# A change to a kernel

A Trainium2 kernel in raw Bass. Each change is traced through the code before it is run; then its result is given, and at the end why.

## The inputs

From the reference program:

~~~python
D_MODEL = 1024
BATCH = 1
SEQ = 512
DEPTH = 1
D_MIX = 2 * D_MODEL
D_POOL = D_MIX // 2
D_MLSTM = D_MIX - D_POOL
POOL_WINDOWS = (2, 4, 8, 16)
N_POOL_GROUPS = len(POOL_WINDOWS)
POOL_GROUP_DIM = D_POOL // N_POOL_GROUPS
N_HEADS = 4
HEAD_DIM = D_MLSTM // N_HEADS
QKV_BLOCK = 4
N_QKV_BLOCKS = D_MLSTM // QKV_BLOCK
CONV_WIDTH = 5
CHUNK = 128
N_DIRS = 2
EPS = 1e-6
NEG_INF = -1e30
DEPTH_2 = 2
N_MIXERS = 2
HEAD_DIM_2 = 64
ROPE_THETA = 10000.0
NORM_EPS = 1e-6
NSA_HEADS = 16
NSA_KV_HEADS = 4
CMP_LEN = 32
CMP_STRIDE = 16
CMP_HIDDEN = 256
SLC_LEN = 64
SLC_TOPK = 16
WIN_LEN = 512
FORCE_BONUS = 1e4
SLC_Q_CHUNK = 16
NSA_IN_DIM = NSA_HEADS * HEAD_DIM_2 + 6 * NSA_KV_HEADS * HEAD_DIM_2 + 3 * NSA_HEADS
SWA_HEADS = 16
SWA_KV_HEADS = 2
SWA_WINDOW = 128
SWA_IN_DIM = SWA_HEADS * HEAD_DIM_2 + 2 * SWA_KV_HEADS * HEAD_DIM_2
Q_BLOCK = 128
D_FF = 2816
CONV_WIDTH_2 = 3
N_A = (DEPTH_2 + 1) // 2
N_B = DEPTH_2 // 2
_drawn_inputs = setup_inputs
def setup_inputs(seed=0):
    out = dict(first_inputs(seed))
    for name, value in second_inputs(seed + 1).items():
        if name != "x":
            out[name + "_2"] = value
    return out
def setup_inputs(seed=0):
    import zlib
    import numpy as np
    out = dict(_drawn_inputs(seed))
    spreads = {}
    factors = {'conv_b': 3.187,
     'nsa_cmp_pe_2': 6.799,
     'nsa_gate_b_2': 3.787,
     'swa_b_qkv_2': 2.982,
     'swa_sinks_2': 59.28,
     'swa_b_o_2': 23.921,
     'ffn_conv_b_2': 3.977,
     'norm_mix_2': 6.056,
     'norm_ffn_2': 2.712,
     'norm_final_2': 7.768}
    for name, (base, spread) in spreads.items():
        noise = np.random.default_rng([zlib.crc32(name.encode()), seed]).standard_normal(out[name].shape)
        drawn = base * np.exp(spread * noise) if base else spread * noise
        out[name] = __import__('jax').numpy.asarray(drawn.astype(out[name].dtype))
    for name, factor in factors.items():
        out[name] = (out[name] * factor).astype(out[name].dtype)
    return out
~~~

## The kernel

This version passes the check below. Parts that the changes do not touch are left out, as marked.

~~~python
from contextlib import ExitStack
import numpy as np
import concourse.bass as bass
from concourse import mybir
F32 = mybir.dt.float32
F32R = mybir.dt.float32r
BF16 = mybir.dt.bfloat16
ALU = mybir.AluOpType
ACT = mybir.ActivationFunctionType
AX = mybir.AxisListType
P = 128
S = 512
NT = S // P
D = 1024
KT = D // P
EPS = 1e-6
HEADS = 4
HD = 256
# ... lines 19 to 22 left out
HQ = 16
DH = 64
NG = 4
CMP = 31
CP = 32
CLEN = 32
FF = 2816
FT = FF // P
FTAPS = 3
RAW = 4
SPL = 2
STAGES = [("in", 32), ("wo_pool", 8), ("wo_m", 8), ("nsa", 21), ("nsa_o", 8), ("gu0", 2 * FT),
          ("down0", FT), ("swa", 10), ("swa_o", 8), ("gu1", 2 * FT), ("down1", FT)]
W0, T0, _w, _t = {}, {}, 0, 0
for _name, _n in STAGES:
    W0[_name], T0[_name] = _w, _t
# ... lines 39 to 46 left out
    _x += _n
# ... lines 48 to 60 stand in the diff
    def __init__(self, eng, sem):
        self.eng, self.sem, self.n, self.off = eng, sem, 0, 0
    def mark(self, ins):
        ins.then_inc(self.sem, 1)
        self.n += 1
        return self.n
    def wait(self, n=None):
        self.eng.wait_ge(self.sem, self.off + (self.n if n is None else n))
def build(nc, a):
    with ExitStack() as ctx:
        def sb(name, shape, dt=F32):
            return ctx.enter_context(nc.sbuf_tensor("sb_" + name, shape, dt))
        def sem(name):
            return ctx.enter_context(nc.semaphore(name))
        R = sb("resid", [P, KT, S])
        XH = sb("x_hi", [P, KT, S], F32R)
        XL = sb("x_lo", [P, KT, S], F32R)
        raw = sb("raw", [P, RAW, KT, P])
        WH = sb("w_hi", [P, SPL, KT, P], F32R)
        WL = sb("w_lo", [P, SPL, KT, P], F32R)
        cols = sb("cols", [P, NCOL])
        rows = sb("rows", [P, NROW])
        ident = sb("ident", [P, P])
# ... lines 84 to 90 stand in the diff
        NA = 30712
        arena = sb("arena", [P, NA])
        def col(name, k=0):
            return cols[:, COLS[name] + k:COLS[name] + k + 1]
        def carve(at, *shape):
            n = int(np.prod(shape))
            v = arena[:, at:at + n]
            if len(shape) == 2:
                v = v.rearrange("p (a b) -> p a b", b=shape[1])
            if len(shape) == 3:
                v = v.rearrange("p (a b c) -> p a b c", b=shape[1], c=shape[2])
            if len(shape) == 4:
                v = v.rearrange("p (a b c d) -> p a b c d", b=shape[1], c=shape[2], d=shape[3])
            return v
        o_u, o_mz, o_c, o_q, o_k, o_v = 0, 4128, 8224, 12320, 16416, 20512
# ... lines 106 to 108 left out
        H = carve(o_u, NT, 1024)
# ... lines 110 to 115 left out
        poolw = carve(o_v, 16, P)
# ... lines 117 to 124 left out
        ACOL = carve(o_nm + S, 8, DH)
# ... lines 126 to 132 stand in the diff
        SQ, RMS = carve(0, 2, S), carve(1024, S)
# ... lines 134 to 136 left out
        QN = carve(o + 2048, KT, S)
# ... lines 138 to 157 stand in the diff
        CV = carve(o + 12292, 2, S)
# ... lines 159 to 165 stand in the diff
        ske = small[:, 28:36].rearrange("p (a b) -> p a b", b=2)
        rec = small[:, 36:44].rearrange("p (a b) -> p a b", b=2)
        nsk = small[:, 44:60]
        cst = small[:, 60:108].rearrange("p (a b) -> p a b", b=16)
        bn6 = small[:, 108:114]
        zero = sb("zero", [P, KT])[:, :]
        mv = sb("mv", [P, 16, 2])
# ... lines 173 to 179 stand in the diff
        tile_split = sem("tile_split")
        tile_used = sem("tile_used")
        freed = sem("freed")
        xh_ready, xl_ready = sem("xh_ready"), sem("xl_ready")
        sq_ready, sq_sum, rms_ready, std_ready = sem("sq_ready"), sem("sq_sum"), sem("rms_ready"), sem("std_ready")
        rstd_ready = sem("rstd_ready")
# ... lines 186 to 193 left out
        q_mm, q_out, vt_mm, vt_out, gate_mm, g16 = (sem(x) for x in ("q_mm", "q_out", "vt_mm", "vt_out", "gate_mm", "g16"))
        g_placed, f_rest, nm_ready, fm_ready, emt_ready, cols_mm, acol_ready = (
            sem(x) for x in ("g_placed", "f_rest", "nm_ready", "fm_ready", "emt_ready", "cols_mm", "acol_ready"))
        a_ready = sem("a_ready")
        m_bc, s_mm1, wd_ready, w_exp, p_ready, num_mm, num_out = (
# ... lines 199 to 206 stand in the diff
        cs_mm, cs_arg, cs_exp, cs_norm, cs_t, cs_tout, cs_o, cs_out = (
            sem(x) for x in ("cs_mm", "cs_arg", "cs_exp", "cs_norm", "cs_t", "cs_tout", "cs_o", "cs_out"))
        s_mm, nmax, p_exp, pt_mm, pt_d, pt_a, o_mm, o_done = (
            sem(x) for x in ("s_mm", "nmax", "p_exp", "pt_mm", "pt_d", "pt_a", "o_mm", "o_done"))
        oa_mm = sem("oa_mm")
        qb_raw, qb_ready = sem("qb_raw"), sem("qb_ready")
# ... lines 213 to 215 left out
        def psum(bank, n=S):
            return PS[:, bank, 0:n]
        def xst(name):
            return X0[name]
# ... lines 220 to 226 stand in the diff
                sp.dma_start(raw[:, s], a["w"][bass.ds(4 * it + s, 1)].rearrange("o p k m -> (o p) k m")
# ... lines 228 to 258 left out
                split(NW // RAW, s)
# ... lines 260 to 266 stand in the diff
                act.dma_start(dst, a[name]).then_inc(consts_in, 16)
            def norm(q, ready, gain=None, x=None, used=0):
                for k in range(KT):
                    act.wait_ge(*ready(k))
                    if 8 * q + k >= 2:
                        act.wait_ge(sq_sum, 8 * q + k - 1)
                    nc.scalar.activation(SQ[:, k % 2], R[:, k], ACT.Square).then_inc(sq_ready, 1)
                    if gain:
                        if used and k == 0:
                            act.wait_ge(tile_used, used)
# ... lines 277 to 284 stand in the diff
            for j in range(KT):
                act.wait_ge(freed, 16 + j + 1)
                nc.scalar.activation(SZ[:, j], SZ[:, j], ACT.Silu).then_inc(sz_ready, 1)
            for j in range(KT):
                act.wait_ge(freed, 24 + j + 1)
# ... lines 290 to 337 left out
            for k in range(KT):
                act.wait_ge(ym_ready, k + 1)
                nc.scalar.copy(XH[:, k], MZ[:, k]).then_inc(xh_ready, 1)
            act.wait_ge(xl_ready, X0["wo_m"] + KT)
            for dst, name in ((cs, "cos"), (sn, "sin"), (CW1[0], "cmp_w1k"), (CW1[1], "cmp_w1v"), (CW2, "cmp_w2")):
# ... lines 343 to 366 stand in the diff
                def exps(v):
# ... lines 368 to 374 left out
                    nc.scalar.activation(PE_[:, v % 2, 0, 0:n], PS[:, 2 + 2 * (v % 2), 0:n], ACT.Exp,
                                         bias=nmr[:, v % 4, 0:1])
                    nc.scalar.activation(PE_[:, v % 2, 1, 0:n], PS[:, 3 + 2 * (v % 2), 0:n], ACT.Exp,
                                         bias=nmr[:, v % 4, 1:2]).then_inc(p_exp, 1)
# ... lines 379 to 412 left out
            act.wait_ge(mid_ready, FT)
            act.wait_ge(tile_used, W0["swa"])
# ... lines 415 to 425 stand in the diff
            ffn(1)
            norm(6, lambda k: (down_added, KT + k + 1))
        @block.vector
        def _(dve):
            step = Steps(dve, dve_step)
            def norm(q, x=None, gain=None):
                if gain:
                    for k in range(KT):
                        dve.wait_ge(xh_ready, X0[x] + k + 1)
                        nc.vector.scalar_tensor_tensor(XL[:, k], R[:, k], col(gain, k), XH[:, k].bitcast(F32),
                                                       ALU.mult, ALU.subtract).then_inc(xl_ready, 1)
                if q == 2:
                    dve.wait_ge(normed, KT)
                dve.wait_ge(sq_sum, 8 * (q + 1))
                nc.vector.tensor_scalar(RMS, psum(7), 1.0 / D, EPS, ALU.mult, ALU.add).then_inc(rms_ready, 1)
                dve.wait_ge(std_ready, q + 1)
                nc.vector.reciprocal(rstd[:], RMS).then_inc(rstd_ready, 1)
                dve.wait_ge(rstd_ready, q + 1)
            def product(stage, j):
                dve.wait_ge(tile_used, W0[stage] + j + 1)
                return (T0[stage] + j) % 2
# ... lines 447 to 449 left out
            def add_residual(stage, bias=None):
                for k in range(KT):
# ... lines 452 to 456 left out
                    ins.then_inc(freed, 1)
            def norm_in_place(gain, n0):
# ... lines 459 to 472 stand in the diff
                step.mark(nc.vector.memset(p, 0.0))
            step.wait()
            for j in range(KT):
                b = product("in", j)
                nc.vector.tensor_tensor(U[:, j, UPAD:UPAD + S], psum(b), rstd[:], ALU.mult).then_inc(freed, 1)
# ... lines 478 to 609 left out
            add_residual("wo_m")
# ... lines 611 to 617 stand in the diff
            for kv in range(2):
                step.mark(nc.vector.memset(XB[kv], 0.0))
# ... lines 620 to 625 stand in the diff
            def rotary(src, c_, s_, out, scale, signal, first=None):
                if ropes[0]:
                    dve.wait_ge(rope_in, ropes[0])
# ... lines 629 to 658 left out
                nc.vector.tensor_tensor(VC[:, j], psum(product("nsa", 2 + j)), rstd[:], ALU.mult).then_inc(freed, 1)
# ... lines 660 to 662 left out
            dve.wait_ge(freed, t0 + 4)
            compression_input(0, KC)
            for n in range(4):
                rotary(psum(product("nsa", 8 + n)), csr, snr, QN[:, n], float(DH) ** -0.5, freed, t0 + 9 + n)
# ... lines 667 to 735 stand in the diff
                    n = P * min(i + 1, 2) if swa else P * (i + 1)
                    dve.wait_ge(s_mm, v + 1)
                    b = 2 + 2 * (v % 2)
                    s_ = PS[:, b:b + 2, 0:n]
# ... lines 740 to 749 left out
                def evac(v):
# ... lines 751 to 755 left out
                    nc.vector.tensor_copy(PT_[:, v % 2, 0, 0:n], psum(6, n)).then_inc(pt_d, 1)
# ... lines 757 to 763 stand in the diff
                        step.wait()
# ... lines 765 to 799 left out
            def ffn(layer):
# ... lines 801 to 831 left out
                for k in range(KT):
# ... lines 833 to 836 left out
                    nc.vector.tensor_tensor(R[:, k], psum(k), R[:, k], ALU.add).then_inc(down_added, 1)
            attention(NSA_UNITS, 0, False)
            attention_out("nsa_o", 0)
            add_residual("nsa_o")
# ... lines 841 to 862 stand in the diff
            norm(5, "gu1", "g_ffn1")
# ... lines 864 to 867 left out
        def _(pe):
            mm = nc.tensor.matmul
            def norm(q):
# ... lines 871 to 877 stand in the diff
                    pe.wait_ge(freed, t - 1)
            def channel_major(stage, j, n, xname=None):
                w, t = W0[stage] + j, T0[stage] + j
                x = X0[xname or stage]
                wait_bank(t)
                pe.wait_ge(tile_split, w + 1)
                s = w % SPL
                for k in range(KT):
                    if j == 0:
                        pe.wait_ge(xh_ready, x + k + 1)
                        pe.wait_ge(xl_ready, x + k + 1)
                    out = psum(t % 2)
                    mm(out, WH[:, s, k], XH[:, k], start=(k == 0), stop=False)
# ... lines 891 to 919 stand in the diff
                if j >= 2:
# ... lines 921 to 994 left out
            for j in range(KT):
                if j >= 2:
                    pe.wait_ge(ym_ready, j - 1)
                for i in range(NT):
                    ins = nc.tensor.transpose(PS[:, 2 + j % 2, P * i:P * (i + 1)], H[:, i, P * j:P * (j + 1)], ident[:])
# ... lines 1000 to 1059 stand in the diff
                    return (range(max(i - 1, 0), i + 1) if swa else range(i + 1))
                def score(v):
                    c, m, i = units[v - v0]
                    js = keys(i)
# ... lines 1064 to 1067 left out
                    for hh in range(2):
                        half = slice(DH * hh, DH * hh + DH)
# ... lines 1070 to 1075 left out
                def turn(v):
# ... lines 1077 to 1081 left out
                    for hh in range(2):
                        for n in range(len(keys(i))):
                            ins = nc.tensor.transpose(PS[:, 6 + hh, P * n:P * (n + 1)], PE_[:, v % 2, hh, P * n:P * (n + 1)],
                                                      ident[:])
# ... lines 1086 to 1092 stand in the diff
                        pe.wait_ge(o_done, v - 1)
# ... lines 1094 to 1101 stand in the diff
                score(v0 + 1)
# ... lines 1103 to 1118 left out
            def ffn(layer):
# ... lines 1120 to 1135 left out
                for f in range(FT):
# ... lines 1137 to 1146 left out
                    ins.then_inc(tile_used, 1)
            attention(NSA_UNITS, 0, False)
            attention_out("nsa_o", 0, len(NSA_UNITS))
            linear("nsa_o")
# ... lines 1151 to 1162 stand in the diff
            linear("swa_o")
# ... lines 1164 to 1174 left out
def _constants():
    r, c = np.arange(P)[:, None], np.arange(P)[None, :]
    low = np.float32(-1e30)
    masks = np.stack([np.where(m, np.float32(0), low) for m in (c >= r, c <= r, c > r)], 1)
# ... lines 1179 to 1185 stand in the diff
        counts.append(np.minimum(pos + w - 1 - left, S - 1) - np.maximum(pos - left, 0) + 1)
# ... lines 1187 to 1203 left out
def _layout(i):
# ... lines 1205 to 1212 left out
    kv = lambda n: nw[:, HQ * DH + 256 * n:HQ * DH + 256 * (n + 1)]
    gates = np.zeros((D, P), np.float32)
# ... lines 1215 to 1221 stand in the diff
    for n in range(2):
# ... lines 1223 to 1233 left out
    for name, v in (("g_in", f["norm_in_g"][0]), ("g_out", f["norm_out_g"]), ("pool_scale", f["pool_scale"][0]),
                    ("conv_w", f["conv_w"][0]), ("conv_b", f["conv_b"][0]), ("mh", f["mh_norm_w"][0]),
# ... lines 1236 to 1241 stand in the diff
    c[0:16, COLS["b_gates"]] = f["b_gates"][0].reshape(16)
# ... lines 1243 to 1249 stand in the diff
    maps = np.stack([f[n][0].reshape(KT, P, 4) for n in ("w_q", "w_k", "w_v")])
# ... lines 1251 to 1270 left out
~~~

## The check

Each version is built for the chip and then run in the instruction-level simulator with its race detector on. The run must end, and the outputs must be finite and agree with the reference within bounds. A version can fail by a data race, a semaphore race, a deadlock, NaN or inf, wrong values, a read of memory that it has not written, or a refusal by the build. The simulator fills memory that was never written with NaN and refuses most reads of bytes that still belong to an earlier tile.

## Change 1, to the kernel above

~~~diff
--- before.py
+++ after.py
@@ -48,13 +48,12 @@
 COLS, _c = {}, 0
 for _name, _n in [("g_in", 8), ("g_out", 8), ("pool_scale", 8), ("conv_w", 40), ("conv_b", 8), ("mh", 8),
                   ("skip", 8), ("b_gates", 1), ("g_mix0", 8), ("g_mix1", 8), ("g_ffn0", 8), ("g_ffn1", 8),
-                  ("g_fin", 8), ("b_q", 8), ("b_k", 1), ("b_o", 8), ("fcw0", 3 * FT), ("fcw1", 3 * FT),
+                  ("g_fin", 8), ("b_q", 8), ("b_k", 1), ("b_v", 1), ("b_o", 8), ("fcw0", 3 * FT), ("fcw1", 3 * FT),
                   ("fcb0", FT), ("fcb1", FT), ("pe_k", 32), ("pe_v", 32)]:
     COLS[_name] = _c
     _c += _n
 NCOL = _c
-ROWS = {"gate_b": (0, 48), "b_v": (48, 128), "sinks": (176, 16)}
-NROW = 192
+NROW = 64
 NSA_UNITS = [(c, m, i) for c in range(8) for m in range(2) for i in range(NT)]
 SWA_UNITS = [(c, 0, i) for c in range(8) for i in range(NT)]
 class Steps:
@@ -84,7 +83,7 @@
         ones = sb("ones", [P, P])
         identb = sb("identb", [P, P], BF16)
         masks = sb("masks", [P, 3, P], BF16)
-        cmask = sb("cmask", [P, NT, CP], BF16)
+        cmask = sb("cmask", [P, NT, P], BF16)
         rstd = sb("rstd", [P, S])
         small = sb("small", [P, 160])
         PS = ctx.enter_context(nc.psum_tensor("ps", [P, 8, S], F32))
@@ -126,7 +125,7 @@
         wqkv = carve(o_c, 3, KT, 4)
         bdm = carve(o_c + 96, 32)
         place_w = carve(o_nm, P)
-        masks32, cmask32 = carve(o_q, 3, P), carve(o_q + 384, NT, CP)
+        masks32, cmask32 = carve(o_q, 3, P), carve(o_q + 384, NT, P)
         G16 = carve(o_u, S)
         gr = [carve(o_u + S * (i + 1), S) for i in range(6)]
         one5 = carve(o_u + S * 7, S)
@@ -138,20 +137,25 @@
         KC, VC = carve(o + 6144, 2, S), carve(o + 7168, 2, S)
         KS, KW = carve(o + 8192, 2, S), carve(o + 9216, 2, S)
         VS, VW = carve(o + 10240, NT, NG, 65), carve(o + 11280, NT, NG, 65)
-        CW1 = [carve(o + 12320 + 4096 * i, 16, 2 * P) for i in range(2)]
-        OA = carve(o + 12320, NT, 8, 2, DH)
-        XB = [carve(o + 20512 + 2048 * i, 16, NG, CP) for i in range(2)]
-        PE_ = carve(o + 20512, 2, 2, S)
-        PT_ = carve(o + 20512 + 2048, 2, 2, S)
-        o2 = o + 24608
+        VN = 96
+        v_rows = [arena[:, o + 10240 + 1040 * m:o + 10240 + 1040 * (m + 1) + VN - 65] for m in range(2)]
+        v_pad = arena[:, o + 12320:o + 12352]
+        o1 = o + 12352
+        CW1 = [carve(o1 + 4096 * i, 16, 2 * P) for i in range(2)]
+        OA = carve(o1, NT, 8, 2, DH)
+        XB = [carve(o1 + 8192 + 2048 * i, 16, NG, CP) for i in range(2)]
+        PE_ = carve(o1 + 8192, 2, 2, S)
+        PT_ = carve(o1 + 10240, 2, 2, S)
+        o2 = o1 + 12288
         CW2 = carve(o2, 2, 2, P)
         HID = [carve(o2 + 512 + 256 * i, 2, NG, CP) for i in range(2)]
-        HIDR = carve(o2 + 1024, 2 * NG, 4, CP)
-        KCC = carve(o2 + 2048, NG, CP)
-        BDV = carve(o2 + 2176, NG, 4, DH)
+        HIDR = carve(o2 + 1024, NG, 2, 2 * CP)
+        BDK = carve(o2 + 1536, 2, P)
+        BDV = carve(o2 + 1792, 2, 4, DH)
         TS, TM = carve(o2 + 3200, S), carve(o2 + 3712, S)
         GT = carve(o2 + 4224, NT, 48)
-        SX, PTC = carve(o + 20512, HQ, CP), carve(o + 22560, NG, P)
+        SX = [carve(o1 + 8192 + 512 * i, HQ, CP) for i in range(2)]
+        PTC = [carve(o1 + 10240 + 512 * i, 4, P) for i in range(2)]
         assert o2 + 4416 <= NA
         MID = carve(o, FT, S)
         AP_ = carve(o + 11264, 2, S + 2)
@@ -159,7 +163,6 @@
         SA = carve(o + 13316, 2, S)
         TU = carve(o + 14340, 2, S)
         TB = KW
-        rcol = small[:, 0:4]
         nmx = small[:, 4:12].rearrange("p (a b) -> p a b", b=2)
         nmr = small[:, 12:20].rearrange("p (a b) -> p a b", b=2)
         esk = small[:, 20:28].rearrange("p (a b) -> p a b", b=2)
@@ -173,7 +176,8 @@
         rv = sb("rv", [P, 16])
         dn = sb("dn", [P, 4])
         consts_in = sem("consts_in")
-        x_in = sem("x_in")
+        x_in = [sem(f"x_in{k}") for k in range(KT)]
+        cols_in = sem("cols_in")
         raw_in = [sem(f"raw_in{i}") for i in range(RAW)]
         zero_set = sem("zero_set")
         hi_made = sem("hi_made")
@@ -199,8 +203,8 @@
             sem(x) for x in ("m_bc", "s_mm1", "wd_ready", "w_exp", "p_ready", "num_mm", "num_out"))
         var_ready, hstd, xhat, yt_mm, skip_ready, ym_ready = (
             sem(x) for x in ("var_ready", "hstd", "xhat", "yt_mm", "skip_ready", "ym_ready"))
-        rope_in, rc_mm, kv_ready, q_ready = sem("rope_in"), sem("rc_mm"), sem("kv_ready"), sem("q_ready")
-        tok_ready = sem("tok_ready")
+        rope_in, kv_ready = sem("rope_in"), sem("kv_ready")
+        tok_t, tok_out = sem("tok_t"), sem("tok_out")
         gt_raw, gt_ready = sem("gt_raw"), sem("gt_ready")
         xb_ready, hid_mm, hid_ready, cmp_mm, cmp_ready = (
             sem(x) for x in ("xb_ready", "hid_mm", "hid_ready", "cmp_mm", "cmp_ready"))
@@ -220,7 +224,7 @@
         @block.sync
         def _(sp):
             for k in range(KT):
-                sp.dma_start(R[:, k, :], a["x"][:, k, :]).then_inc(x_in, 16)
+                sp.dma_start(R[:, k, :], a["x"][:, k, :]).then_inc(x_in[k], 16)
             def load(it, s, first=False):
                 if not first:
                     sp.wait_ge(tile_split, 4 * it + (s - RAW + 1))
@@ -260,7 +264,9 @@
         @block.scalar
         def _(act):
             step = Steps(act, act_step)
-            for dst, name in ((cols[:], "cols"), (ones[:], "ones"), (wqkv, "wqkv"), (bdm, "bdm"), (poolw, "pool_w"),
+            for dst, name in ((cols[:], "cols"), (ones[:], "ones")):
+                act.dma_start(dst, a[name]).then_inc(cols_in, 16)
+            for dst, name in ((wqkv, "wqkv"), (bdm, "bdm"), (poolw, "pool_w"),
                               (invc, "invc"), (wg, "wg"), (ident[:], "ident"), (rows[:], "rows"),
                               (masks32, "masks"), (cmask32, "cmask"),
                               (place_w[0:16], "place")):
@@ -277,8 +283,8 @@
                         nc.scalar.mul(XH[:, k], R[:, k], col(gain, k)).then_inc(xh_ready, 1)
                 act.wait_ge(rms_ready, q + 1)
                 nc.scalar.activation(RMS, RMS, ACT.Sqrt).then_inc(std_ready, 1)
-            act.wait_ge(consts_in, 16 * 12)
-            norm(0, lambda k: (x_in, 16 * KT), "g_in")
+            act.wait_ge(cols_in, 32)
+            norm(0, lambda k: (x_in[k], 16), "g_in")
             for j in range(KT):
                 act.wait_ge(conv_ready, j + 1)
                 nc.scalar.activation(C[:, j], C[:, j], ACT.Silu).then_inc(c_ready, 1)
@@ -343,24 +349,46 @@
                 act.dma_start(dst, a[name]).then_inc(consts_in, 16)
             norm(1, lambda k: (freed, T0["wo_m"] + k + 1))
             norm(2, lambda k: (normed, k + 1), "g_mix0", used=W0["nsa"])
-            for i in range(NT):
-                act.wait_ge(freed, T0["nsa"] + 21)
-                nc.scalar.activation(GT[:, i], GT[:, i], ACT.Sigmoid).then_inc(gt_ready, 1)
             for kv in range(2):
                 act.wait_ge(hid_mm, kv + 1)
                 nc.scalar.activation(HID[kv], PS[:, 2 + kv, 0:2 * P].rearrange("p (a b c) -> p a b c", a=2, b=NG),
                                      ACT.Gelu_apprx_tanh).then_inc(hid_ready, 1)
-            for i in range(NT):
+            act.wait_ge(gt_raw, 1)
+            nc.scalar.activation(GT, GT, ACT.Sigmoid).then_inc(gt_ready, 1)
+            def c_exp(i):
                 act.wait_ge(cs_arg, i + 1)
-                nc.scalar.activation(SX, SX, ACT.Exp).then_inc(cs_exp, 1)
+                nc.scalar.activation(SX[i % 2], SX[i % 2], ACT.Exp).then_inc(cs_exp, 1)
+            def c_tout(i):
                 act.wait_ge(cs_t, i + 1)
-                nc.scalar.copy(PTC, psum(6).rearrange("p (g t) -> p g t", g=NG)).then_inc(cs_tout, 1)
-                for g in range(NG):
-                    act.wait_ge(cs_o, 4 * i + 2 * (g // 2) + 2)
-                    ins = nc.scalar.copy(OA[:, i, 4 * (g // 2):4 * (g // 2) + 4, g % 2, :],
-                                         PS[:, 4 + g // 2, 256 * (g % 2):256 * (g % 2) + 256].rearrange(
-                                             "p (r d) -> p r d", r=4))
-                    ins.then_inc(cs_out, 1)
+                if i >= 2:
+                    act.wait_ge(cs_o, 2 * (i - 1))
+                nc.scalar.copy(PTC[i % 2], psum(6).rearrange("p (g t) -> p g t", g=NG)).then_inc(cs_tout, 1)
+            def c_out(i):
+                for gp in range(2):
+                    act.wait_ge(cs_o, 2 * i + gp + 1)
+                    nc.scalar.copy(OA[:, i, 4 * gp:4 * gp + 4].rearrange("p c a d -> p (c a d)"), psum(4 + gp)
+                                   ).then_inc(cs_out, 1)
+            def values_out(n):
+                act.wait_ge(tok_t, n + 2)
+                g = 2 * (n % 2)
+                nc.scalar.copy((VS, VW)[n // 2][:, :, g:g + 2, 0:DH], psum(7).rearrange("p (t g d) -> p t g d", t=NT, d=DH)
+                               ).then_inc(tok_out, 1)
+            c_exp(0)
+            values_out(0)
+            c_exp(1)
+            c_tout(0)
+            values_out(1)
+            c_out(0)
+            c_tout(1)
+            c_exp(2)
+            values_out(2)
+            c_out(1)
+            c_tout(2)
+            c_exp(3)
+            values_out(3)
+            c_out(2)
+            c_tout(3)
+            c_out(3)
             def n_keys(i, swa):
                 return P * min(i + 1, 2) if swa else P * (i + 1)
             def attention(units, v0, swa):
@@ -415,11 +443,13 @@
             for dst, name in ((cs, "cos"), (sn, "sin")):
                 act.dma_start(dst, a[name]).then_inc(consts_in, 16)
             norm(4, lambda k: (down_added, k + 1), "g_mix1", used=W0["swa"])
-            for j in range(9):
+            for j in range(10):
                 act.wait_ge(freed, T0["swa"] + j + 1)
                 b = TB[:, j % 2]
-                nc.scalar.activation(b, b, ACT.Identity, bias=col("b_k") if j == 0 else col("b_q", j - 1)
-                                     ).then_inc(qb_ready, 1)
+                bias = col("b_k") if j == 0 else col("b_q", j - 1) if j < 9 else col("b_v")
+                nc.scalar.activation(b, b, ACT.Identity, bias=bias).then_inc(qb_ready, 1)
+            act.wait_ge(tok_t, 6)
+            nc.scalar.copy(VS[:, :, 0:2, 0:DH], psum(7).rearrange("p (t g d) -> p t g d", t=NT, d=DH)).then_inc(tok_out, 1)
             attention(SWA_UNITS, len(NSA_UNITS), True)
             attention_out("swa_o", KT)
             norm(5, lambda k: (freed, T0["swa_o"] + k + 1), "g_ffn1", used=W0["gu1"])
@@ -459,14 +489,15 @@
                 for k in range(KT):
                     nc.vector.scalar_tensor_tensor(R[:, k], R[:, k], col(gain, k), rstd[:], ALU.mult, ALU.mult
                                                    ).then_inc(normed, 1)
-            dve.wait_ge(consts_in, 16 * 12)
+            dve.wait_ge(cols_in, 32)
+            norm(0, "in", "g_in")
+            dve.wait_ge(consts_in, 16 * 10)
             for n in range(3):
                 step.mark(nc.vector.tensor_tensor(
                     BD[n], wqkv[:, n].unsqueeze(2).broadcast_to([P, KT, 32, 4]),
                     bdm.unsqueeze(1).unsqueeze(3).broadcast_to([P, KT, 32, 4]), ALU.mult))
             for dst, src in ((identb[:], ident[:]), (masks[:], masks32), (cmask[:], cmask32)):
                 step.mark(nc.vector.tensor_copy(dst, src))
-            norm(0, "in", "g_in")
             step.mark(nc.vector.memset(U[:, :, 0:UPAD], 0.0))
             step.mark(nc.vector.memset(U[:, :, US - UPAD:US], 0.0))
             for p in px:
@@ -611,7 +642,7 @@
             norm(1)
             norm_in_place("g_out", 0)
             norm(2, "nsa", "g_mix0")
-            dve.wait_ge(consts_in, 16 * 17)
+            dve.wait_ge(consts_in, 16 * 15)
             rotary_tables = [(csr, cs), (snr, sn)]
             for dst, src in rotary_tables:
                 step.mark(nc.vector.tensor_tensor(dst, src, rstd[:], ALU.mult))
@@ -620,6 +651,8 @@
             step.mark(nc.vector.memset(BDV, 0.0))
             step.mark(nc.vector.memset(VS[:, :, :, DH:DH + 1], 1.0))
             step.mark(nc.vector.memset(VW[:, :, :, DH:DH + 1], 1.0))
+            step.mark(nc.vector.memset(v_pad, 0.0))
+            step.mark(nc.vector.memset(BDK, 0.0))
             step.wait()
             swap = [p ^ 16 for p in range(32)]
             ropes = [0]
@@ -667,69 +700,79 @@
             compression_input(1, VC)
             for n in range(4, 8):
                 rotary(psum(product("nsa", 8 + n)), csr, snr, QN[:, n], float(DH) ** -0.5, freed, t0 + 9 + n)
-            dve.wait_ge(rc_mm, 1)
-            step.mark(nc.vector.tensor_copy(rcol, psum(6).rearrange("p (t x) -> p t x", x=P)[:, :, 0]))
-            step.wait()
-            def values(stage, j, dst, bias=None):
-                b = product(stage, j)
-                for i in range(NT):
-                    src = PS[:, b, P * i:P * (i + 1)]
-                    if bias is None:
-                        ins = nc.vector.tensor_scalar(dst(i), src.rearrange("p (g d) -> p g d", d=DH), rcol[:, i:i + 1],
-                                                      None, ALU.mult)
-                    else:
-                        ins = nc.vector.scalar_tensor_tensor(dst(i), src.rearrange("p (g d) -> p g d", d=DH),
-                                                             rcol[:, i:i + 1], bias, ALU.mult, ALU.add)
-                    if i < NT - 1:
-                        step.mark(ins)
-                    else:
-                        ins.then_inc(freed, 1)
-            for n, V in ((0, VS), (1, VS), (2, VW), (3, VW)):
-                values("nsa", 16 + n, lambda i, V=V, g=2 * (n % 2): V[:, i, g:g + 2, 0:DH])
-            b = product("nsa", 20)
-            for i in range(NT):
-                ins = nc.vector.scalar_tensor_tensor(GT[:, i], PS[:, b, 48 * i:48 * (i + 1)], rcol[:, i:i + 1], rows[:, 0:48],
-                                                     ALU.mult, ALU.add)
-                if i < NT - 1:
-                    step.mark(ins)
-                else:
-                    ins.then_inc(freed, 1)
-            dve.wait_ge(hid_ready, 2)
-            nc.vector.tensor_copy(HIDR, HID[1].rearrange("p a g c -> p (a g) c").unsqueeze(2).broadcast_to(
-                [P, 2 * NG, 4, CP])).then_inc(kv_ready, 1)
-            dve.wait_ge(cmp_mm, 1)
-            nc.vector.tensor_copy(KCC, PS[:, 4, 0:P].rearrange("p (g c) -> p g c", g=NG)).then_inc(cmp_ready, 1)
-            dve.wait_ge(cmp_mm, 2)
-            for r in range(4):
-                q = slice(32 * r, 32 * r + 32)
-                nc.vector.tensor_copy(BDV[q, :, r, :], PS[q, 5, 0:256].rearrange("p (g d) -> p g d", g=NG)).then_inc(cmp_ready, 1)
-            dve.wait_ge(gt_ready, NT)
-            for i in range(NT):
+            def tokens(j):
+                b = product("nsa", 16 + j)
+                if j >= 2:
+                    dve.wait_ge(tok_t, j - 1)
+                nc.vector.tensor_tensor((TS, TM)[j % 2], psum(b), rstd[:], ALU.mult).then_inc(freed, 1)
+            def c_arg(i):
+                s_ = PS[:, 2:4, :].rearrange("p a (r c) -> p a r c", c=P)[:, :, :, 0:2 * CP]
                 dve.wait_ge(cs_mm, i + 1)
-                if i >= 1:
-                    dve.wait_ge(cs_norm, i)
-                s_ = PS[:, 2:4, 0:256].rearrange("p o (h c) -> p o h c", c=CP)
-                step.mark(nc.vector.tensor_reduce(cst[:, 0], s_, AX.X, ALU.max, negate=True))
+                if i >= 2:
+                    dve.wait_ge(cs_t, i - 1)
+                step.wait()
+                for gp in range(2):
+                    step.mark(nc.vector.tensor_reduce(cst[:, 0, 8 * gp:8 * gp + 8],
+                                                      s_[:, gp].rearrange("p r (o c) -> p r o c", c=CP), AX.X, ALU.max, negate=True))
                 step.wait()
                 step.mark(nc.vector.tensor_scalar(cst[:, 0], cst[:, 0], 1e20, None, ALU.min))
                 step.wait()
-                if i >= 1:
-                    dve.wait_ge(cs_t, i)
-                nc.vector.tensor_tensor(SX.rearrange("p (o h) c -> p o h c", o=2), s_,
-                                        cst[:, 0].rearrange("p (o h) -> p o h", o=2).unsqueeze(3).broadcast_to([P, 2, HQ // 2, CP]),
-                                        ALU.add).then_inc(cs_arg, 1)
+                for gp in range(2):
+                    ins = nc.vector.tensor_tensor(
+                        SX[i % 2][:, 8 * gp:8 * gp + 8].rearrange("p (r o) c -> p r o c", o=2),
+                        s_[:, gp].rearrange("p r (o c) -> p r o c", c=CP),
+                        cst[:, 0, 8 * gp:8 * gp + 8].rearrange("p (r o) -> p r o", o=2).unsqueeze(3).broadcast_to([P, 4, 2, CP]),
+                        ALU.add)
+                    if gp == 0:
+                        step.mark(ins)
+                    else:
+                        ins.then_inc(cs_arg, 1)
+            def c_norm(i):
                 dve.wait_ge(cs_exp, i + 1)
-                step.mark(nc.vector.tensor_reduce(cst[:, 1], SX, AX.X, ALU.add))
+                step.mark(nc.vector.tensor_reduce(cst[:, 1], SX[i % 2], AX.X, ALU.add))
                 step.wait()
                 step.mark(nc.vector.tensor_scalar(cst[:, 1], cst[:, 1], 1e-30, None, ALU.max))
                 step.wait()
                 step.mark(nc.vector.reciprocal(cst[:, 2], cst[:, 1]))
                 step.wait()
                 step.mark(nc.vector.tensor_tensor(
-                    cst[:, 2].rearrange("p (o g r) -> p o g r", o=2, g=2), cst[:, 2].rearrange("p (o g r) -> p o g r", o=2, g=2),
-                    GT[:, i].rearrange("p (g o r m) -> p o g r m", g=2, o=2, m=3)[:, :, :, :, 0], ALU.mult))
+                    cst[:, 2].rearrange("p (g r o) -> p g r o", g=2, o=2), cst[:, 2].rearrange("p (g r o) -> p g r o", g=2, o=2),
+                    GT[:, i].rearrange("p (g o r m) -> p g r o m", g=2, o=2, m=3)[:, :, :, :, 0], ALU.mult))
                 step.wait()
-                nc.vector.tensor_tensor(SX, SX, cst[:, 2].unsqueeze(2).broadcast_to([P, HQ, CP]), ALU.mult).then_inc(cs_norm, 1)
+                nc.vector.tensor_tensor(SX[i % 2], SX[i % 2], cst[:, 2].unsqueeze(2).broadcast_to([P, HQ, CP]), ALU.mult
+                                        ).then_inc(cs_norm, 1)
+                dve.wait_ge(cs_norm, i + 1)
+            dve.wait_ge(rope_in, 14)
+            tokens(0)
+            dve.wait_ge(hid_ready, 2)
+            nc.vector.tensor_copy(HIDR, HID[1].rearrange("p a (g o) c -> p (a g) (o c)", g=2).unsqueeze(2).broadcast_to(
+                [P, NG, 2, 2 * CP])).then_inc(kv_ready, 1)
+            dve.wait_ge(cmp_mm, 1)
+            for odd in range(2):
+                q = slice(DH * odd, DH * odd + DH)
+                nc.vector.tensor_copy(BDK[q, :, CP * odd:CP * odd + CP],
+                                      PS[q, 4, 0:P].rearrange("p (g o c) -> p g o c", g=2, o=2)[:, :, odd]).then_inc(cmp_ready, 1)
+            dve.wait_ge(cmp_mm, 2)
+            for r in range(4):
+                q = slice(32 * r, 32 * r + 32)
+                nc.vector.tensor_copy(BDV[q, :, r, :], PS[q, 5, 0:256].rearrange("p (g d) -> p g d", g=2)[:, :, 0:DH]
+                                      ).then_inc(cmp_ready, 1)
+            tokens(1)
+            dve.wait_ge(tok_t, 1)
+            nc.vector.tensor_tensor(GT, psum(7).rearrange("p (t x) -> p t x", x=P)[:, :, 0:48],
+                                    rows[:, 0:48].unsqueeze(1).broadcast_to([P, NT, 48]), ALU.add).then_inc(gt_raw, 1)
+            c_arg(0)
+            tokens(2)
+            dve.wait_ge(gt_ready, 1)
+            c_norm(0)
+            c_arg(1)
+            tokens(3)
+            c_norm(1)
+            c_arg(2)
+            tokens(4)
+            c_norm(2)
+            c_arg(3)
+            c_norm(3)
             def attention(units, v0, swa):
                 def maxima(v):
                     c, m, i = units[v - v0]
@@ -757,7 +800,7 @@
                 def output(v):
                     c, m, i = units[v - v0]
                     dve.wait_ge(o_mm, v + 1)
-                    o_ = PS[:, v % 2, 0:130].rearrange("p (a b) -> p a b", b=65)
+                    o_ = PS[:, v % 2, 0:2 * VN].rearrange("p (a b) -> p a b", b=VN)
                     if swa:
                         dve.wait_ge(p_exp, v + 1)
                         step.mark(nc.vector.tensor_tensor(rec[:, 2], o_[:, :, DH], esk[:, v % 4], ALU.add))
@@ -841,22 +884,19 @@
             norm(3, "gu0", "g_ffn0")
             ffn(0)
             norm(4, "swa", "g_mix1")
-            step.mark(nc.vector.tensor_scalar(nsk, rows[:, 176:192], -1.0, None, ALU.mult))
+            step.mark(nc.vector.tensor_scalar(nsk, rows[:, 48:64], -1.0, None, ALU.mult))
             step.mark(nc.vector.memset(VS[:, :, :, DH:DH + 1], 1.0))
-            dve.wait_ge(consts_in, 16 * 19)
+            dve.wait_ge(consts_in, 16 * 17)
             t0 = T0["swa"]
             for j in range(10):
-                if j < 9:
-                    b = product("swa", j)
-                    nc.vector.tensor_tensor(TB[:, j % 2], psum(b), rstd[:], ALU.mult).then_inc(freed, 1)
+                b = product("swa", j)
+                if j >= 2:
+                    dve.wait_ge(rope_in, 14 + j - 1)
+                nc.vector.tensor_tensor(TB[:, j % 2], psum(b), rstd[:], ALU.mult).then_inc(freed, 1)
                 if j >= 1:
                     dve.wait_ge(qb_ready, j)
                     rotary(TB[:, (j - 1) % 2], cs, sn, KS[:, 0] if j == 1 else QN[:, j - 2],
                            1.0 if j == 1 else float(DH) ** -0.5, None)
-            dve.wait_ge(rc_mm, 2)
-            step.mark(nc.vector.tensor_copy(rcol, psum(6).rearrange("p (t x) -> p t x", x=P)[:, :, 0]))
-            step.wait()
-            values("swa", 9, lambda i: VS[:, i, 0:2, 0:DH], rows[:, 48:176].rearrange("p (g d) -> p g d", d=DH))
             attention(SWA_UNITS, len(NSA_UNITS), True)
             attention_out("swa_o", KT)
             add_residual("swa_o", "b_o")
@@ -871,7 +911,7 @@
                 for k in range(KT):
                     pe.wait_ge(sq_ready, 8 * q + k + 1)
                     if k == 0 and q == 0:
-                        pe.wait_ge(consts_in, 16 * 12)
+                        pe.wait_ge(cols_in, 32)
                     mm(psum(7), ones[:], SQ[:, k % 2], start=(k == 0), stop=(k == KT - 1)).then_inc(sq_sum, 1)
             def wait_bank(t):
                 if t >= 2:
@@ -891,29 +931,19 @@
                     mm(out, WH[:, s, k], XL[:, k], start=False, stop=False)
                     ins = mm(out, WL[:, s, k], XH[:, k], start=False, stop=(k == KT - 1))
                 ins.then_inc(tile_used, 1)
-            def token_major(stage, j, n):
-                w, t = W0[stage] + j, T0[stage] + j
-                wait_bank(t)
-                pe.wait_ge(tile_split, w + 1)
-                s = w % SPL
-                for i in range(NT):
-                    out = PS[:, t % 2, n * i:n * (i + 1)]
-                    tt = slice(P * i, P * (i + 1))
-                    for k in range(KT):
-                        mm(out, XH[:, k, tt], WH[:, s, k, 0:n], start=(k == 0), stop=False)
-                        mm(out, XL[:, k, tt], WH[:, s, k, 0:n], start=False, stop=False)
-                        ins = mm(out, XH[:, k, tt], WL[:, s, k, 0:n], start=False, stop=(k == KT - 1))
-                ins.then_inc(tile_used, 1)
-            def linear(stage, n=KT):
+            def linear(stage, n=KT, q=None):
                 for j in range(n):
                     channel_major(stage, j, n)
-            def rms_columns(q):
-                pe.wait_ge(rstd_ready, q + 1)
+                    if j == 0 and q is not None:
+                        norm(q)
+            def turn_values(n, src, ready, value, bank_free):
+                pe.wait_ge(ready, value)
+                if bank_free:
+                    pe.wait_ge(tok_out, bank_free - 1)
                 for i in range(NT):
-                    ins = nc.tensor.transpose(PS[:, 6, P * i:P * (i + 1)], rstd[:, P * i:P * (i + 1)], ident[:])
-                ins.then_inc(rc_mm, 1)
-            norm(0)
-            linear("in", 32)
+                    ins = nc.tensor.transpose(PS[:, 7, P * i:P * (i + 1)], src[:, P * i:P * (i + 1)], ident[:])
+                ins.then_inc(tok_t, 1)
+            linear("in", 32, 0)
             for j in range(KT):
                 if j == 0:
                     pe.wait_ge(pooled_ready, KT)
@@ -1000,60 +1030,81 @@
                 ins.then_inc(yt_mm, 1)
             linear("wo_m")
             norm(1)
-            norm(2)
-            for j in range(16):
-                channel_major("nsa", j, 21)
-            rms_columns(2)
-            for j in range(16, 20):
-                token_major("nsa", j, P)
-            token_major("nsa", 20, 48)
+            linear("nsa", 16, 2)
             pe.wait_ge(xb_ready, 32)
-            pe.wait_ge(consts_in, 16 * 17)
+            pe.wait_ge(consts_in, 16 * 15)
             for kv in range(2):
                 for ht in range(2):
                     for m in range(16):
                         ins = mm(PS[:, 2 + kv, P * ht:P * (ht + 1)], CW1[kv][:, m, P * ht:P * (ht + 1)],
                                  XB[kv][:, m].rearrange("p g c -> p (g c)"), start=(m == 0), stop=(m == 15))
                 ins.then_inc(hid_mm, 1)
+            channel_major("nsa", 16, 21)
             pe.wait_ge(hid_ready, 2)
             for ht in range(2):
                 ins = mm(PS[:, 4, 0:P], CW2[:, 0, ht], HID[0][:, ht].rearrange("p g c -> p (g c)"), start=(ht == 0), stop=(ht == 1))
             ins.then_inc(cmp_mm, 1)
             pe.wait_ge(kv_ready, 1)
-            for g in range(NG):
+            for gp in range(2):
                 for ht in range(2):
-                    ins = mm(PS[:, 5, DH * g:DH * (g + 1)], HIDR[:, NG * ht + g].rearrange("p r c -> p (r c)"),
-                             CW2[:, 1, ht, 0:DH], start=(ht == 0), stop=(ht == 1))
+                    ins = mm(PS[:, 5, P * gp:P * (gp + 1)], HIDR[:, 2 * ht + gp].rearrange("p r c -> p (r c)"),
+                             CW2[:, 1, ht], start=(ht == 0), stop=(ht == 1))
             ins.then_inc(cmp_mm, 1)
-            pe.wait_ge(rope_in, 14)
-            pe.wait_ge(cmp_ready, 5)
-            for i in range(NT):
-                tt = slice(P * i, P * (i + 1))
-                if i >= 1:
+            def c_scores(i):
+                if i == 0:
+                    pe.wait_ge(rope_in, 14)
+                    pe.wait_ge(cmp_ready, 6)
+                else:
                     pe.wait_ge(cs_arg, i)
-                for odd in range(2):
-                    mm(PS[:, 2 + odd, 0:256].rearrange("p (h c) -> p h c", c=CP), identb[:],
-                       cmask[:, i].unsqueeze(1).broadcast_to([P, HQ // 2, CP]), start=True, stop=False)
-                for h in range(HQ // 2):
-                    for odd in range(2):
-                        half = slice(DH * odd, DH * odd + DH)
-                        ins = mm(PS[:, 2 + odd, CP * h:CP * (h + 1)], QN[half, h, tt], KCC[half, 2 * (h // 4) + odd],
-                                 start=False, stop=(h == HQ // 2 - 1))
+                for gp in range(2):
+                    mm(psum(2 + gp).rearrange("p (r c) -> p r c", c=P), identb[:],
+                       cmask[:, i].unsqueeze(1).broadcast_to([P, 4, P]), start=True, stop=False)
+                    for r in range(4):
+                        ins = mm(PS[:, 2 + gp, P * r:P * (r + 1)], QN[:, 4 * gp + r, P * i:P * (i + 1)], BDK[:, gp],
+                                 start=False, stop=(r == 3))
                 ins.then_inc(cs_mm, 1)
+            def c_turn(i):
                 pe.wait_ge(cs_norm, i + 1)
                 if i >= 1:
                     pe.wait_ge(cs_tout, i)
-                for g in range(NG):
-                    ins = nc.tensor.transpose(PS[:, 6, P * g:P * (g + 1)],
-                                              SX[:, 4 * g:4 * g + 4].rearrange("p r c -> p (r c)"), ident[:])
+                for n in range(4):
+                    ins = nc.tensor.transpose(PS[:, 6, P * n:P * (n + 1)],
+                                              SX[i % 2][:, 4 * n:4 * n + 4].rearrange("p r c -> p (r c)"), ident[:])
                 ins.then_inc(cs_t, 1)
+            def c_out(i):
                 pe.wait_ge(cs_tout, i + 1)
-                for g in range(NG):
-                    if i >= 1:
-                        pe.wait_ge(cs_out, 4 * (i - 1) + 2 * (g // 2) + 2)
-                    mm(PS[:, 4 + g // 2, 256 * (g % 2):256 * (g % 2) + 256], PTC[:, 2 * (g % 2) + g // 2],
-                       BDV[:, g].rearrange("p r d -> p (r d)"), start=True, stop=True).then_inc(cs_o, 1)
-            pe.wait_ge(cs_out, 16)
+                for n in range(4):
+                    if i >= 1 and n % 2 == 0:
+                        pe.wait_ge(cs_out, 2 * (i - 1) + n // 2 + 1)
+                    ins = mm(PS[:, 4 + n // 2, 256 * (n % 2):256 * (n % 2) + 256], PTC[i % 2][:, n],
+                             BDV[:, n // 2].rearrange("p r d -> p (r d)"), start=True, stop=True)
+                    if n % 2 == 1:
+                        ins.then_inc(cs_o, 1)
+            t0 = T0["nsa"]
+            channel_major("nsa", 17, 21)
+            turn_values(0, TS, freed, t0 + 17, 0)
+            c_scores(0)
+            channel_major("nsa", 18, 21)
+            pe.wait_ge(gt_raw, 1)
+            turn_values(1, TM, freed, t0 + 18, 0)
+            c_scores(1)
+            c_turn(0)
+            channel_major("nsa", 19, 21)
+            turn_values(2, TS, freed, t0 + 19, 2)
+            c_out(0)
+            c_turn(1)
+            c_scores(2)
+            channel_major("nsa", 20, 21)
+            turn_values(3, TM, freed, t0 + 20, 3)
+            c_out(1)
+            c_turn(2)
+            c_scores(3)
+            turn_values(4, TS, freed, t0 + 21, 4)
+            c_out(2)
+            c_turn(3)
+            c_out(3)
+            pe.wait_ge(tok_out, 4)
+            pe.wait_ge(cs_out, 8)
             pe.wait_ge(freed, T0["nsa_o"])
             def attention(units, v0, swa):
                 def keys(i):
@@ -1086,7 +1137,6 @@
                     ins.then_inc(pt_mm, 1)
                 def output(v):
                     c, m, i = units[v - v0]
-                    V = VS if swa else (VS, VW)[m]
                     pe.wait_ge(pt_d, v + 1)
                     pe.wait_ge(pt_a, v + 1)
                     if v >= 2:
@@ -1094,8 +1144,9 @@
                     for hh in range(2):
                         js = keys(i)
                         for n, j in enumerate(js):
-                            ins = mm(PS[:, v % 2, 65 * hh:65 * hh + 65], PT_[:, v % 2, hh, P * n:P * (n + 1)],
-                                     V[:, j, hh + (0 if swa else 2 * (c // 4))], start=(n == 0), stop=(n == len(js) - 1))
+                            at = 65 * (NG * j + hh + (0 if swa else 2 * (c // 4)))
+                            ins = mm(PS[:, v % 2, VN * hh:VN * (hh + 1)], PT_[:, v % 2, hh, P * n:P * (n + 1)],
+                                     v_rows[0 if swa else m][:, at:at + VN], start=(n == 0), stop=(n == len(js) - 1))
                     ins.then_inc(o_mm, 1)
                 last = v0 + len(units)
                 score(v0)
@@ -1151,12 +1202,9 @@
             norm(3)
             ffn(0)
             pe.wait_ge(down_added, KT)
-            norm(4)
-            for j in range(9):
-                channel_major("swa", j, 10)
-            rms_columns(4)
-            token_major("swa", 9, P)
-            pe.wait_ge(freed, T0["swa"] + 10)
+            linear("swa", 10, 4)
+            turn_values(10, TB[:, 1], qb_ready, 10, 5)
+            pe.wait_ge(tok_out, 5)
             pe.wait_ge(rope_in, 14 + 9)
             attention(SWA_UNITS, len(NSA_UNITS), True)
             attention_out("swa_o", KT, len(NSA_UNITS) + len(SWA_UNITS))
@@ -1179,7 +1227,8 @@
     pos = np.arange(S)
     end = np.arange(CP) * 16 + CLEN - 1
     cm = np.where((end[None, :] <= pos[:, None]) & (np.arange(CP)[None, :] < CMP), np.float32(0), low)
-    cmask = np.ascontiguousarray(cm.reshape(NT, P, CP).transpose(1, 0, 2))
+    cm = np.concatenate([cm, cm, np.zeros((S, 2 * CP), np.float32)], 1)
+    cmask = np.ascontiguousarray(cm.reshape(NT, P, P).transpose(1, 0, 2))
     counts = []
     for w in WINDOWS:
         left = (w - 1) // 2
@@ -1215,7 +1264,7 @@
     gates[:, 0:48] = nw[:, HQ * DH + 6 * 256:]
     k4, k2 = rot(range(4)), rot(range(2))
     nsa = np.concatenate([kv(0)[:, k4], kv(1), kv(2)[:, k4], kv(4)[:, k4], nw[:, :HQ * DH][:, rot(head_nsa)],
-                          kv(3), kv(5), gates], 1)
+                          gates, kv(3), kv(5)], 1)
     sw, sbias = f["swa_w_qkv_2"][0], f["swa_b_qkv_2"][0]
     swa = np.concatenate([sw[:, HQ * DH:HQ * DH + P][:, k2], sw[:, :HQ * DH][:, rot(head_swa)], sw[:, HQ * DH + P:]], 1)
     gu = []
@@ -1236,6 +1285,7 @@
                     ("skip", f["skip_w"][0]), ("g_mix0", f["norm_mix_2"][0]), ("g_mix1", f["norm_mix_2"][1]),
                     ("g_ffn0", f["norm_ffn_2"][0]), ("g_ffn1", f["norm_ffn_2"][1]), ("g_fin", f["norm_final_2"]),
                     ("b_q", sbias[:HQ * DH][rot(head_swa)]), ("b_k", sbias[HQ * DH:HQ * DH + P][k2]),
+                    ("b_v", sbias[HQ * DH + P:]),
                     ("b_o", f["swa_b_o_2"][0]), ("fcw0", f["ffn_conv_w_2"][0]), ("fcw1", f["ffn_conv_w_2"][1]),
                     ("fcb0", f["ffn_conv_b_2"][0]), ("fcb1", f["ffn_conv_b_2"][1])):
         put(name, _vec(v))
@@ -1243,7 +1293,7 @@
     pe = f["nsa_cmp_pe_2"][0]
     put("pe_k", np.tile(pe[0].T[PERM], (2, 1)))
     put("pe_v", np.tile(pe[1].T, (2, 1)))
-    row = np.concatenate([f["nsa_gate_b_2"][0], sbias[HQ * DH + P:], f["swa_sinks_2"][0]])
+    row = np.concatenate([f["nsa_gate_b_2"][0], f["swa_sinks_2"][0]])
     w1, w2 = f["nsa_cmp_w1_2"][0], f["nsa_cmp_w2_2"][0]
     w1 = [w1[0].reshape(CLEN, DH, 256)[:, PERM].reshape(16, P, 256), w1[1].reshape(16, P, 256)]
     w2 = [np.concatenate([x, x], 1).reshape(2, P, P) for x in (w2[0][:, PERM], w2[1])]
~~~

### Trace

1. The hunks, in order.
 - Tables: `COLS` gains `b_v`, `ROWS` is dropped, `NROW` becomes 64.
 - `cmask` and `cmask32` widen from CP to P per tile.
 - Arena after `VW`: `v_rows`, `v_pad`, and `o1 = o + 12352`; new `BDK`, `HIDR`, `BDV`; two-slot `SX` and `PTC`; `rcol` dropped.
 - Semaphores: `x_in` becomes a list of 8; `cols_in`, `tok_t`, `tok_out` are new; `rc_mm`, `q_ready`, `tok_ready` are dropped.
 - Sync: each x load signals its own `x_in[k]`.
 - Scalar: cols and ones go to `cols_in`; the first norm waits per tile; the compressed branch is software-pipelined; `b_v` is added as a column bias.
 - Vector: `norm(0)` precedes the constant expansion; `tokens`, `c_arg`, `c_norm` are new; `values` is removed.
 - Tensor: `token_major` and `rms_columns` are removed; `turn_values` uses bank 7; `linear(stage, n, q)` places `norm(q)` after product 0; compressed scores use `BDK`; output width becomes 96.
 - Host: `cmask` padding, gate columns moved before the values, `b_v`, shorter `row`.

2. Constant counts. The old list had 12 transfers: cols, ones, wqkv, bdm, pool_w, invc, wg, ident, rows, masks, cmask, place. Two now go to `cols_in` (32) and ten to `consts_in` (160). Five more (cos, sin, w1k, w1v, w2) give 15, and two more give 17. The waits `16 * 10`, `16 * 15`, `16 * 17` and `cols_in, 32` are all full sums, as the Trainium skill's DMA page demands. This closes.

3. Do the other engines still wait for ident and the expanded maps? Tensor now waits only for `cols_in` early. Vector waits `consts_in, 16 * 10` before its first `freed` of the "in" stage, and from t = 2 on `wait_bank(t)` makes Tensor wait on `freed`. Later Tensor reads of those constants are therefore behind Vector's wait. This closes on `pe.wait_ge(freed, t - 1)`.

4. Per-tile x loads. `norm(0, lambda k: (x_in[k], 16), "g_in")` waits for the whole increment of the one transfer into `R[:, k, :]`. Each semaphore has one transfer, so no other increment can satisfy it. Vector reads `R[:, k]` only after `xh_ready`. This closes.

5. Arena sizes. `v_rows` has width 1040 + 31 = 1071; the largest start is 65 * (4*3 + 3) = 975, and 975 + 96 = 1071, just inside. For `VW` the last 31 columns run from o + 12320 to o + 12351, inside `v_pad`, which Vector zeroes. `BDK` is o2 + 1536 to 1792, `BDV` 1792 to 2304, and `TS` starts at 3200. The growth is 32 columns (128 bytes), and the assert's total is o + 29056; the value of o stands in left-out lines. Nothing printed contradicts the fit.

6. The order of the first product and the first norm on Tensor. The old lines were `norm(0)` and then `linear("in", 32)`. The new line is `linear("in", 32, 0)`, whose body runs `channel_major(stage, j, n)` and only then `if j == 0 and q is not None: norm(q)`. So Tensor's first instructions belong to `channel_major("in", 0, 32)`.
 - t = 0, so `wait_bank` adds no wait; `tile_split >= 1` comes from the weight pipeline.
 - Then for k = 0..7: `pe.wait_ge(xh_ready, x + k + 1)` and `pe.wait_ge(xl_ready, x + k + 1)`, with x = `X0["in"]`, the base of the first stage.
 - The sum-of-squares products, `mm(psum(7), ones[:], SQ[:, k % 2], ...).then_inc(sq_sum, 1)`, come only after all eight of these.

 Can Scalar publish all eight `XH` tiles without any `sq_sum`?

7. Scalar's norm with q = 0, by hand. The printed loop and the diff's context line adjoin, so the body is complete up to the `XH` write:
 - k = 0: waits `x_in[0] >= 16`; 8*0 + 0 = 0 is below 2, so no `sq_sum` wait; writes `SQ[:, 0]`, `sq_ready` = 1; writes `XH[:, 0]`, first `xh_ready`.
 - k = 1: likewise, `SQ[:, 1]`, `sq_ready` = 2, `XH[:, 1]`, second `xh_ready`.
 - k = 2: the condition `8 * q + k >= 2` holds, so `act.wait_ge(sq_sum, 8 * q + k - 1)` waits for `sq_sum >= 1`. This stands before the square of tile 2 and before `nc.scalar.mul(XH[:, k], ...)` for tile 2, in the same loop.

 Scalar cannot give the third `xh_ready` before `sq_sum` reaches 1.

8. Who can raise `sq_sum` from 0? The only printed increment is Tensor's `norm(q)`. In program order Tensor first waits, at k = 2 of product 0, for `xh_ready` one more than Scalar has given. Tensor waits for Scalar's third tile; Scalar waits for Tensor's first sum.

9. Could something slip past? The Trainium skill's TensorE page grants that engine only a pull-ahead of weight loads; matmuls stay in program order, so the norm's matmuls cannot overtake the blocked product. Scalar's queue is strict FIFO by the same page. Vector's `norm(0, "in", "g_in")` makes `XL[:, 0]` and `XL[:, 1]` and then waits for the third `xh_ready` too, so it raises nothing that helps. `SQ, RMS = carve(0, 2, S), carve(1024, S)` confirms two `SQ` slots, not eight, so the wait on `sq_sum` is a real slot limit. The cycle does not depend on DMA timing.

10. The other uses of the same form. `linear("nsa", 16, 2)` has the q = 2 norm: at k = 0 Scalar already waits `sq_sum >= 15`, satisfied by norm 1's 16 sums; k = 1 waits for 16; k = 2 waits for 17, which norm 2 alone would give after product 0. `linear("swa", 10, 4)` has the same shape, with 33 needed at k = 2. Both would stop too, but are never reached.

11. The compressed branch. `c_scores(i)` waits `cs_arg, i` before rewriting banks 2 and 3, `c_turn(i)` waits `cs_tout, i` before rewriting bank 6, and `c_arg(i)` waits `cs_t, i - 1` before reusing slot i % 2 of `SX`. Bank 7 is guarded by `tok_out`: transposes 2, 3 and 4 wait for 1, 2 and 3, and transpose 1 waits for `gt_raw`. These counts agree with the producers.

12. Build legality. The 96-wide value operand, the [P, 2, 192-column] output and the 128-wide `cmask` broadcast each stay within one bank (4 * 128 = 512 fp32). No refusal is visible in the printed lines.

13. Weighing. The cycle of steps 6 to 9 is certain on every schedule and sits in the first norm, before any output or later phase. No race or unwritten read is seen among the first two tiles. The forecast is that the run stops with Tensor waiting on `xh_ready` and Scalar on `sq_sum`.

Verdict before the run: it deadlocks (chance of passing: 3 in 100).

### Result

The version deadlocked.

~~~text
DeadlockException: Deadlock detected!
simulate(): machine quiescent with 17 timeline(s) still parked — deadlock:
  core 0 I-11770: parked on SemWait { wait: SyncWait { sync_type: semaphore, id: 116, ant_name: Some("tile_split"), wait_mode: sem_ge_reg, wait_value: None, wait_reg: Some("SP_tmp_89") }, receive_overhead_ns: 0 }
  core 0 I-146: parked on SemWait { wait: SyncWait { sync_type: semaphore, id: 117, ant_name: Some("tile_used"), wait_mode: sem_ge_imm, wait_value: Some(1), wait_reg: None }, receive_overhead_ns: 35 }
  core 0 I-1719: parked on SemWait { wait: SyncWait { sync_type: semaphore, id: 119, ant_name: Some("xh_ready"), wait_mode: sem_ge_imm, wait_value: Some(3), wait_reg: None }, receive_overhead_ns: 7 }
[cut]
~~~

## Trying a fix

Steps 6 to 9 found this: I-1719, parked on `xh_ready` at 3, fits Tensor's wait at k = 2 of product 0, `tile_used` at 1 likely follows it, and the message is cut before Scalar's wait. Step 10's two calls are mended as well.

~~~diff
--- before.py
+++ after.py
@@ -908,6 +908,6 @@
         def _(pe):
             mm = nc.tensor.matmul
-            def norm(q):
-                for k in range(KT):
+            def norm(q, ks=range(KT)):
+                for k in ks:
                     pe.wait_ge(sq_ready, 8 * q + k + 1)
                     if k == 0 and q == 0:
@@ -917,5 +917,5 @@
                 if t >= 2:
                     pe.wait_ge(freed, t - 1)
-            def channel_major(stage, j, n, xname=None):
+            def channel_major(stage, j, n, xname=None, q=None):
                 w, t = W0[stage] + j, T0[stage] + j
                 x = X0[xname or stage]
@@ -924,4 +924,6 @@
                 s = w % SPL
                 for k in range(KT):
+                    if q is not None:
+                        norm(q, [k])
                     if j == 0:
                         pe.wait_ge(xh_ready, x + k + 1)
@@ -934,7 +936,5 @@
             def linear(stage, n=KT, q=None):
                 for j in range(n):
-                    channel_major(stage, j, n)
-                    if j == 0 and q is not None:
-                        norm(q)
+                    channel_major(stage, j, n, None, q if j == 0 else None)
             def turn_values(n, src, ready, value, bank_free):
                 pe.wait_ge(ready, value)
~~~

Tensor now sums square k before it waits for `XH` tile k, so Scalar's wait at tile k + 2 can always be met, for q = 0, 2 and 4. The sums in bank 7 alternate with the product in bank 0 or 1, two separate accumulation groups. No semaphore total changes. The remaining risk is a second fault in the rewritten compressed branch or in a left-out line, which the stop at the start hid; the printed waits there agree. Chance of passing: 83 in 100.

The patched version passed the check.

The pass confirms the cycle and that the sums of q = 0, 2 and 4 can sit inside product 0; no run tested the hunks singly, and the patched version was not run on a chip. Vector's `norm(0, "in", "g_in")` waits for `xh_ready` at the same count, so the message alone does not say whether I-1719 is Tensor's wait or Vector's; both belong to the same stop. It is a cure with no added wait on Scalar, which squares tile k before writing `XH` tile k. It gives up running the norm after the whole product. Calling `norm(q)` ahead of the loop in `linear` also breaks the cycle, but undoes the overlap.

## Why change 1 failed

The deciding rule is in the code: two in-order streams wait on each other. The Trainium skill's TensorE page keeps matmuls in program order and Scalar strict FIFO, so a chip would hang too (not run). In the kernel before the change, Tensor ran `norm(0)`, `norm(2)` and `norm(4)` ahead of the products, which protected the same Scalar lines.

The trace in hindsight. The trace's forecast of a deadlock was right, and steps 6 to 8 decided it. Step 12 is false at "the [P, 2, 192-column] output": `o_` is 192 columns split as [P, 2, 96], and each matmul writes 96; its bank conclusion holds. Step 10's "norm 1's 16 sums" is false: norm 1 gives 8, and 16 is the total of norms 0 and 1; the wait for 15 is still met. Its two later stops were not run in the failing version; the patched version gets past both norms, since `linear` passes q on for all three calls. Step 5 left o unseen, and step 6 took `X0["in"]` as the base from left-out lines, which the value 3 supports. The pass settles, for this check, the fit of step 5 and the compressed-branch and build questions of steps 11 and 12.

To carry over. When work is moved ahead of other work on an engine that runs in order, list every semaphore the moved work waits for and check whether its producers can reach that count without an increment that only the delayed work gives; here it was a slot wait inside the producer's loop.
